# A change to a kernel

A Trainium2 kernel in raw Bass. Each change is traced through the code before it is run; then its result is given, and at the end why.

## The inputs

From the reference program:

~~~python
D_MODEL = 1024
BATCH = 1
SEQ = 512
DEPTH = 2
HG_HEADS = 4
HG_DIM = 128
HG_WIDTH = HG_HEADS * HG_DIM
HG_CHUNK = 64
NSA_HEADS = 8
NSA_KV_HEADS = 2
NSA_GROUP = NSA_HEADS // NSA_KV_HEADS
NSA_DIM = 64
NSA_WIDTH = NSA_HEADS * NSA_DIM
NSA_KV_WIDTH = NSA_KV_HEADS * NSA_DIM
CMP_LEN = 32
CMP_STRIDE = 16
CMP_HIDDEN = 256
SLC_LEN = 64
SLC_TOP = 16
SLC_QBLOCK = 32
WINDOW = 512
SWA_QBLOCK = 128
N_BRANCH = 3
MIX_WIDTH = HG_WIDTH + NSA_WIDTH
D_FF = ((8 * D_MODEL + 3 * 256 - 1) // (3 * 256)) * 256
ROPE_THETA = 10000.0
RMS_EPS = 1e-6
NEG = -1e30
FORCED_SCORE = 1e9
IN_SPLITS = (HG_WIDTH, HG_WIDTH, HG_WIDTH, HG_WIDTH, NSA_WIDTH,
             NSA_KV_WIDTH, NSA_KV_WIDTH, NSA_KV_WIDTH, NSA_KV_WIDTH, NSA_KV_WIDTH, NSA_KV_WIDTH,
             NSA_HEADS * N_BRANCH)
IN_WIDTH = sum(IN_SPLITS)
IN_SPLIT_POINTS = tuple(int(v) for v in np.cumsum(IN_SPLITS)[:-1])
DEPTH_2 = 1
HEAD_DIM = 64
FOX_HEADS = 8
FOX_WIDTH = FOX_HEADS * HEAD_DIM
DIFF_HEADS = 4
def setup_inputs(seed=0):
    out = dict(first_inputs(seed))
    for name, value in second_inputs(seed + 1).items():
        if name != "x":
            out[name + "_2"] = value
    return out
def setup_inputs(seed=0):
    import zlib
    import numpy as np
    out = dict(_drawn_inputs(seed))
    spreads = {}
    factors = {'hg_lb_logits': 5.621,
     'q_gain': 4.261,
     'k_gain': 4.115,
     'cmp_pe_k': 3.168,
     'g_mix_2': 3.455,
     'b_fgate_2': 4.58,
     'lambda_q2_2': 3.255,
     'lambda_k2_2': 8.0,
     'g_diff_sub_2': 7.875,
     'g_cross_2': 8.0,
     'g_mem_2': 8.0,
     'g_ffn_2': 2.915,
     'b_group_2': 8.0,
     'b_expert_2': 8.0,
     'g_final_2': 2.757}
    for name, (base, spread) in spreads.items():
        noise = np.random.default_rng([zlib.crc32(name.encode()), seed]).standard_normal(out[name].shape)
        drawn = base * np.exp(spread * noise) if base else spread * noise
        out[name] = __import__('jax').numpy.asarray(drawn.astype(out[name].dtype))
    for name, factor in factors.items():
        out[name] = (out[name] * factor).astype(out[name].dtype)
    return out
~~~

## The kernel

This version passes the check below. Parts that the changes do not touch are left out, as marked.

~~~python
from contextlib import ExitStack
import numpy as np
import concourse.bass as bass
from concourse import mybir
F32 = mybir.dt.float32
F32R = mybir.dt.float32r
BF16 = mybir.dt.bfloat16
I32 = mybir.dt.int32
ALU = mybir.AluOpType
ACT = mybir.ActivationFunctionType
AX = mybir.AxisListType
P = 128
T = 512
D = 1024
KO = D // P
QT = T // P
DEPTH = 2
HEADS = 8
CMP_N = (T - 32) // 16 + 1
FF = 2816
FFC = FF // P
RING = 4
MEM = 256
NEXP = 32
OVER = 7
NEG = -1e30
T_HF, T_HQ, T_HG = 0, 4, 8
T_NQ = 12
T_C = 18
T_HI = 20
T_V = 24
T_CMP = 26
T_WO = 34
T_FFI = 42
T_FFO = 86
T_LAYER = 108
B_FQ, B_FK, B_FV, B_DQ, B_DK, B_DV, B_CK, B_CV = 0, 4, 8, 12, 16, 20, 24, 26
B_GA, B_AB, B_WO, B_CQ, B_CO, B_TILES = 28, 44, 52, 60, 62, 64
NTILES = DEPTH * T_LAYER + B_TILES
C_MIX, C_FFN, C_GN, C_QG, C_KG, C_PE, C_LB, NCOL = 0, 8, 16, 17, 18, 21, 85, 93
ARENA = 20480
LEVELS = 7
MISC = 8 * 24 + 2 * 2 * 64
M_MIX, M_MEM, M_CROSS, M_FFN, M_SUB, M_FREQ, M_BF, M_WF, M_LAM, M_WGE, M_BGE, M_IOTA, M_E, M_P, M_Q, M_END = (
    0, 8, 16, 24, 32, 33, 34, 35, 99, 355, 643, 679, 807, 839, 840, 848)
OVB = OVER + 1
NBLK = NEXP + OVB + 2
EMPTY = 8192.0
K_ONES, K_BEFORE, K_TID = (2 + QT) * P, (3 + QT) * P, (4 + QT) * P
K_GRAM = K_TID + 8
TWO_PI = 2 * np.pi
ROPES = 7
EV = dict(
    tile=T_LAYER,
    whi=T_LAYER, split=T_LAYER,
    sq=16, sqsum=9, rstd=2, xr=8, xh=16, xn=16,
    xs=30, xsh=FFC,
    res=14, h=16,
    params=2,
    evac=20,
# ... lines 61 to 71 left out
CREDIT = dict(tile=RING, evac=2, rrstd=1, rope=1, h=8, act=2)
def build(nc, ring_w, xT_in, cols_in, misc_in, tabs_in, masks_in, par_in, sel_in, pos_in, memT_in, gfin_in,
          w_gate, w_up, w_down, hm_dram, y_dram, out):
    ctx = ExitStack()
    with ctx:
        def sb(name, shape, dt=F32):
            return ctx.enter_context(nc.sbuf_tensor(name, shape, dt))
        PS = ctx.enter_context(nc.psum_tensor("PS", [P, 8, 512], F32))
        xT = sb("xT", [P, KO, T])
        def aliased(dt, *shapes):
            with ExitStack() as scope:
                return [scope.enter_context(nc.sbuf_tensor(name, shape, dt)) for name, shape in shapes]
        xh, xl = aliased(F32R, ("xh", [P, KO, T]), ("xl", [P, KO, T]))
        xraw = sb("xraw", [P, 2 * KO * T])
        xn = xraw[:, 0:KO * T].rearrange("p (a b) -> p a b", b=T)
# ... lines 87 to 90 left out
        whi = sb("whi", [P, 2, 1024], F32R)
# ... lines 92 to 110 left out
        def at_(off, *shape):
            n = int(np.prod(shape))
            assert off + n <= ARENA, (off, n)
            v = arena[:, off:off + n]
            if len(shape) == 2:
                v = v.rearrange("p (a b) -> p a b", b=shape[1])
            elif len(shape) == 3:
                v = v.rearrange("p (a b c) -> p a b c", b=shape[1], c=shape[2])
            elif len(shape) == 4:
                v = v.rearrange("p (a b c d) -> p a b c d", b=shape[1], c=shape[2], d=shape[3])
            return v
# ... lines 122 to 127 left out
        AT = at_(13824, 16, P)
# ... lines 129 to 131 left out
        VC = at_(19968, 2, 4, 64)
        E = at_(0, LEVELS, T)
# ... lines 134 to 143 left out
        LOADED = dict(G=8192, U=12288, D=16384)
        HIGH = dict(G=arena_r[:, 0:4096], U=arena_r[:, 4096:8192], D=xl[:, :, :].rearrange("p a b -> p (a b)"))
        def loaded(w, k):
            return arena[:, LOADED[w] + 1024 * k:LOADED[w] + 1024 * k + 1024]
        def high(w, k):
            return HIGH[w][:, 1024 * k:1024 * k + 1024]
        def low(w, k):
            return arena_r[:, LOADED[w] + 1024 * k:LOADED[w] + 1024 * k + 1024]
# ... lines 152 to 174 left out
        DB = ekb[:, :, :].rearrange("p (v a) (g s) -> p v a g s", a=2, g=2)
# ... lines 176 to 186 left out
        sems = {k: ctx.enter_context(nc.semaphore(k)) for k in EV}
        slot = [ctx.enter_context(nc.semaphore(f"slot{i}")) for i in range(RING)]
        s_in = ctx.enter_context(nc.semaphore("s_in"))
        s_tab = ctx.enter_context(nc.semaphore("s_tab"))
        s_out = ctx.enter_context(nc.semaphore("s_out"))
        s_pre = ctx.enter_context(nc.semaphore("s_pre"))
        a_ch = ctx.enter_context(nc.semaphore("a_ch"))
        v_ch = ctx.enter_context(nc.semaphore("v_ch"))
        g_ch = ctx.enter_context(nc.semaphore("g_ch"))
        NIN = 4
# ... lines 197 to 225 left out
        MS = {k: ctx.enter_context(nc.semaphore("m_" + k)) for k in (
# ... lines 227 to 229 left out
        MS.update({k: [ctx.enter_context(nc.semaphore(f"m_{k}{u}")) for u in range(n)]
                   for k, n in (("xg", 2), ("wG", 2), ("wU", 2), ("wD", 2), ("yd", 2), ("yg", QT))})
        def lin(i, u, mult=1, c=0):
            v = i * (2 * mult) + (u * mult + c)
            return max(v, 0) if isinstance(v, int) else v
        def dma_of(i, u):
            v = (i + u // 2) * 16 + 16
            return max(v, 0) if isinstance(v, int) else v
        def blocks(eng, body, first, end):
            body(first // 2, 0, False, True)
            body(first // 2, 1, True, True)
            with eng.Fori(first // 2 + 1, end // 2 - 1) as i:
                body(i, 0, True, True)
                body(i, 1, True, True)
            body(end // 2 - 1, 0, True, True)
            body(end // 2 - 1, 1, True, False)
        def overflow(eng):
            return eng.If(eng.value_load(ovi[0:1, 8:9], min_val=0, max_val=OVER) > 0)
        def nth(name, l, n):
            return l * EV[name] + (n + CREDIT.get(name, 0))
        def nsa_items():
            items = []
            for qt in range(QT):
# ... lines 253 to 261 left out
                for br in range(2):
                    for h in range(HEADS):
# ... lines 264 to 269 left out
                        full[br].append(dict(kind="full", n=n, sc=sc, nb=qt + 1, pv=pv,
                                             L=Lt[:, qt % 2, 8 + 8 * br + h:9 + 8 * br + h]))
# ... lines 272 to 281 left out
        def causal_item(kind, qt, q, kk, pv, L, extra=()):
            n = P * (qt + 1)
            sc = [(0, n, q, kk)] + list(extra) + [(n - P, n, ident_b, causal_b)]
            return dict(kind=kind, n=n, sc=sc, nb=qt + 1, pv=pv, L=L)
# ... lines 286 to 305 left out
                def mixes(q):
                    s = slice(q * P, q * P + P)
                    return [dict(kind="mix", mixn=2 * q + 1, nb=4, src=ftmp[:, 0, :], dst=slice(0, 4), cols=s),
                            dict(kind="mix", mixn=2 * q + 2, nb=4, src=ftmp[:, 1, :], dst=slice(4, 8), cols=s,
                                 sub=True)]
# ... lines 311 to 325 left out
                def mix(q):
                    return dict(kind="mix", mixn=8 + q + 1, nb=2, src=ftmp[:, 0, 0:256], dst=coT[:, :, q * P:q * P + P])
# ... lines 328 to 350 left out
        NSA = nsa_items()
        BL2 = block2_items()
        CROSS = cross_items(64, 72)
        LAG_T, LAG_V = 3, 4
# ... lines 355 to 361 left out
            def load_tiles(first, end):
                with sp.Fori(first // RING, end // RING) as i:
                    for s in range(RING):
                        sp.wait_ge(sems["tile"], i * RING + (s + 1))
                        sp.dma_start(ring[:, s, :], ring_w[i * RING + s]).then_inc(slot[s], 16)
# ... lines 367 to 375 left out
            def load(w, i, u, e):
                for h in range(2):
                    sp.wait_ge(MS["use" + w], lin(i, u, 2, h - 1))
                    src = {"G": w_gate, "U": w_up, "D": w_down}[w][e]
                    lo = LOADED[w] + 2048 * h
                    sp.dma_start(arena[:, lo:lo + 2048], src[:, 2048 * h:2048 * h + 2048]).then_inc(MS["w" + w][h], 16)
            def feed(i, u, expert, prev, next_):
                if prev:
                    load("U", i, u, expert(0))
                    if prev != "first":
                        load("D", i, u - 1, expert(-1))
                if next_:
                    load("G", i, u + 1, expert(1))
            def first_loads(i, e):
                for w in "GUD":
                    load(w, i, 0, e)
# ... lines 392 to 421 left out
        def _(pool):
            def split(base, t):
                pool.wait_ge(slot[t % RING], base * (16 // RING) + 16 * (t // RING + 1))
                pool.wait_ge(sems["tile"], base + (t - 1 + RING))
                pool.sem_inc(g_ch, 1)
                nc.gpsimd.tensor_scalar(whi[:, t % 2, :], ring[:, t % RING, :], 1.0, 0.0, ALU.mult, ALU.add
                                        ).then_inc(sems["whi"], 1)
                pool.wait_ge(sems["whi"], base + (t + 1))
                nc.gpsimd.tensor_tensor(wlo[:, t % RING, :], ring[:, t % RING, :], whi[:, t % 2, :], ALU.subtract
                                        ).then_inc(sems["split"], 1)
            def unsplit(base, t):
                pool.wait_ge(slot[t % RING], base * (16 // RING) + 16 * (t // RING + 1))
                pool.wait_ge(sems["split"], base + t)
                pool.sem_inc(sems["whi"], 1)
                pool.sem_inc(sems["split"], 1)
            def decayed(l, h, half):
                if half == 0:
                    pool.wait_ge(sems["eexp"], nth("eexp", l, h + 1))
                    pool.wait_ge(sems["evac"], nth("evac", l, 5 + h))
                for j in range(LEVELS)[4 * half:4 * half + 4]:
                    w = 64 >> j
# ... lines 443 to 469 left out
            def gather(i, u):
                pool.wait_ge(MS["xt"], lin(i, u, 1, -1))
                pool.sem_inc(MS["go"], 1)
                nc.gpsimd.tensor_copy(idxi[:, u % 2:u % 2 + 1], tabx[:, i * 2 + u, :]).then_inc(MS["gx"], 1)
                pool.wait_ge(MS["gx"], lin(i, u, 1, 1))
                pool.sem_inc(MS["go"], 1)
                pool.indirect_dma_start(xg[u % 2], None, hm_dram, bass.IndirectOffsetOnAxis(
                    ap=idxi[:, u % 2:u % 2 + 1], axis=0), bounds_check=T - 1, oob_is_err=False
                    ).then_inc(MS["xg"][u % 2], 16)
            def scatter(i, u):
                pool.wait_ge(MS["yea"], lin(i, u, 1, 1))
                pool.wait_ge(MS["yev"], lin(i, u, 1, 1))
                pool.sem_inc(MS["go"], 1)
                nc.gpsimd.tensor_copy(idyi[:, u % 2:u % 2 + 1], taby[:, i * 2 + u, :]).then_inc(MS["gy"], 1)
                pool.wait_ge(MS["gy"], lin(i, u, 1, 1))
                pool.sem_inc(MS["go"], 1)
                pool.indirect_dma_start(y_dram.rearrange("k q p d -> (k q p) d"), bass.IndirectOffsetOnAxis(
                    ap=idyi[:, u % 2:u % 2 + 1], axis=0), ysb[u % 2], None, bounds_check=2 * T - 1, oob_is_err=False
                    ).then_inc(MS["yd"][u % 2], 16)
# ... lines 489 to 492 left out
            def moe_g(i, u, prev, next_):
                gather(i, u + 2)
                if prev:
                    scatter(i, u - 1)
# ... lines 497 to 506 left out
        def _(act_e):
            def ln_exp_tables():
                if tables["set"] != "ln exp":
                    act_e.preload_act_table_set("natural_log_exp_and_others")
                tables["set"] = "ln exp"
            tables = {"set": None}
            def norm_rstd(l, n, hn, m, src=xT, w=T, bank=0):
                ln_exp_tables()
                for c in range(KO):
# ... lines 516 to 520 left out
                    nc.scalar.activation(sq2[:, c % 2, 0:w], src[:, c, :], ACT.Square).then_inc(sems["sq"], 1)
                act_e.wait_ge(sems["sqsum"], nth("sqsum", l, 8 * n + 8))
                nc.scalar.activation(lnb[:, 0:w], PS[:, bank, 0:w], ACT.Ln, bias=eps[:, 0:1]).then_inc(a_ch, 1)
                act_e.wait_ge(a_ch, a_step())
                nc.scalar.activation(rstd[:, 0:w], lnb[:, 0:w], ACT.Exp, scale=-0.5).then_inc(sems["rstd"], 1)
                if m is not None:
                    for c in range(KO):
                        act_e.wait_ge(sems["xr"], nth("xr", l, 8 * m + c + 1))
                        nc.scalar.activation(xh[:, c, :], xr[:, c, :], ACT.Identity).then_inc(sems["xh"], 1)
            def late_norm(l):
                ln_exp_tables()
                for c in range(KO):
                    act_e.wait_ge(sems["h"], nth("h", l, c + 1))
                    nc.scalar.activation(xh[:, c, :], xT[:, c, :], ACT.Identity, scale=lcol[:, C_FFN + c:C_FFN + c + 1]
                                         ).then_inc(sems["xh"], 1)
                    nc.scalar.activation(sq8[:, c, :], xT[:, c, :], ACT.Square).then_inc(sems["sq"], 1)
                act_e.wait_ge(sems["sqsum"], nth("sqsum", l, 9))
                nc.scalar.activation(lnb[:, :], PS[:, 4, :], ACT.Ln, bias=eps[:, 0:1]).then_inc(a_ch, 1)
                act_e.wait_ge(a_ch, a_step())
                nc.scalar.activation(rstd[:, :], lnb[:, :], ACT.Exp, scale=-0.5).then_inc(sems["rstd"], 1)
            ch = {"base": 0, "n": 0}
            def a_step():
                ch["n"] += 1
                return ch["base"] + ch["n"]
            def head_squares(l, h):
                if h >= 2:
                    act_e.wait_ge(sems["hst"], nth("hst", l, h - 1))
                nc.scalar.activation(sq2[:, h % 2, :], mixT[:, h, :], ACT.Square).then_inc(sems["hsq"], 1)
            def rope_evac(l, r, src, n):
                if r >= 2:
                    act_e.wait_ge(sems["qn"], nth("qn", l, r - 1))
                gain = lcol[:, C_QG:C_QG + 1] if r < 4 else lcol[:, C_KG + (r - 3) % 3:C_KG + (r - 3) % 3 + 1]
                nc.scalar.activation(qg[:, r % 2, 0:n], src, ACT.Identity, scale=gain)
                return nc.scalar.activation(sq2[:, r % 2, 0:n], src, ACT.Square)
            def evac(l, t):
                act_e.wait_ge(sems["tile"], nth("tile", l, tile_of(t) + 1))
                src = PS[:, t % 2, :]
                if t < 12:
# ... lines 559 to 567 left out
                else:
                    ins = nc.scalar.activation(craw[:, t - 18, :], src, ACT.Identity)
                ins.then_inc(sems["evac"], 1)
            def step(l, kind, i):
                if kind == "norm" and i == 1:
# ... lines 573 to 669 left out
                    def body(j):
                        for u in range(2):
                            act_e.wait_ge(sems["scaled"], l * (2 * FFC) + j * 4 + (2 * u + 1))
                            act_e.wait_ge(sems["act"], l * FFC + j * 2 + (u + 1))
                            nc.scalar.activation(sq2[:, u, :], ftmp[:, u, :], ACT.Silu).then_inc(sems["silu"], 1)
# ... lines 675 to 677 left out
            def step2(kind, i):
# ... lines 679 to 688 left out
                elif kind == "feat":
                    act_e.wait_ge(sems["tile"], nth("tile", l, tile2_of(i) + 1))
                    src = PS[:, i % 2, :]
                    if i < 4:
# ... lines 693 to 695 left out
                    elif i < 16:
                        r = i - 8
                        act_e.wait_ge(sems["rope"], nth("rope", l, max(r - 1, 0)))
                        ins = nc.scalar.activation(qnb[:, r % 2, :], src, ACT.Identity, scale=0.125 if r < 4 else 1.0)
                    elif i < 18:
# ... lines 701 to 704 left out
                    else:
                        ins = nc.scalar.activation(cqT[:, i - 34, :], src, ACT.Identity, scale=0.125)
                    ins.then_inc(sems["evac"], 1)
                elif kind == "flog":
                    act_e.wait_ge(sems["fl"], nth("fl", 0, 1))
# ... lines 710 to 778 left out
            def highs(w, i, u):
                for k in range(4):
                    act_e.wait_ge(MS["w" + w][k // 2], lin(i, u, 16, 16))
                    nc.scalar.activation(high(w, k), loaded(w, k), ACT.Identity).then_inc(MS["high" + w], 1)
            highs("G", 0, 0)
            act_e.wait_ge(MS["lgT"], 1)
# ... lines 785 to 799 left out
            def xgt_a(i, u):
                act_e.wait_ge(MS["xt"], lin(i, u, 1, 1))
                act_e.wait_ge(MS["useU"], lin(i, u, 2, -2))
                nc.scalar.activation(xgT[u % 2][0], PS[:, 0:2, :].rearrange("p c (a b) -> p (c a) b", b=P),
                                     ACT.Identity).then_inc(MS["xea"], 1)
            def silu(i, u):
                act_e.wait_ge(MS["useG"], lin(i, u, 2, 2))
                act_e.wait_ge(MS["hm"], lin(i, u, 1, 0))
                nc.scalar.activation(hsilu, PS[:, 2, :], ACT.Silu).then_inc(MS["sl"], 1)
            def ht_copy(i, u):
                act_e.wait_ge(MS["ht"], lin(i, u, 1, 1))
                act_e.wait_ge(MS["useD"], lin(i, u, 2, -2))
                nc.scalar.activation(hT[u % 2][0], PS[:, 4, :].rearrange("p (a b) -> p a b", b=P), ACT.Identity
                                     ).then_inc(MS["he"], 1)
            def y_a(i, u):
                act_e.wait_ge(MS["useD"], lin(i, u, 2, 2))
                act_e.wait_ge(MS["yd"][(u - 2) % 2], dma_of(i, u - 2))
                nc.scalar.activation(ysb[u % 2][:, 0:T], PS[:, 5, :], ACT.Identity).then_inc(MS["yea"], 1)
            def moe_a(i, u, prev, next_):
                xgt_a(i, u + 1)
                if prev:
                    ht_copy(i, u - 1)
                highs("U", i, u)
                if prev:
                    highs("D", i, u - 1)
                silu(i, u)
                if next_:
                    highs("G", i, u + 1)
                if prev:
                    y_a(i, u - 1)
            def last_a(i):
                ht_copy(i, 1)
                highs("D", i, 1)
                y_a(i, 1)
# ... lines 834 to 851 left out
        def _(v):
            ch = {"base": 0, "n": 0}
            def v_step():
                ch["n"] += 1
                return ch["base"] + ch["n"]
            def low_parts(l, m):
                for c in range(KO):
                    v.wait_ge(sems["xh"], nth("xh", l, 8 * m + c + 1))
                    nc.vector.tensor_tensor(xl[:, c, :], xr[:, c, :], xh[:, c, :], ALU.subtract
                                            ).then_inc(sems["xn"], 1)
            def stream(l, k, tile, value, buf=None):
                buf = k % 2 if buf is None else buf
                v.wait_ge(sems["tile"], tile)
                nc.vector.tensor_copy(xs[:, buf, 0, :], value).then_inc(v_ch, 1)
                v.wait_ge(v_ch, v_step())
                nc.vector.tensor_tensor(xs[:, buf, 1, :], value, xs[:, buf, 0, :], ALU.subtract
                                        ).then_inc(sems["xs"], 1)
            def step(l, kind, i):
# ... lines 870 to 885 left out
                elif kind == "gate_h":
                    v.wait_ge(sems["evac"], nth("evac", l, i + 1))
                    nc.vector.tensor_scalar(ftmp[:, i % 2, :], kT[:, i, :], lcol[:, C_LB + 4 + i:C_LB + 5 + i],
                                                  lcol[:, C_LB + i:C_LB + i + 1], ALU.mult, ALU.add).then_inc(v_ch, 1)
# ... lines 890 to 958 left out
                    v.wait_ge(sems["evac"], nth("evac", l, 19 + i))
# ... lines 960 to 976 left out
                    v.wait_ge(sems["evac"], nth("evac", l, 12))
# ... lines 978 to 1120 left out
                        v.wait_ge(sems["evac"], nth("evac", l, 34))
# ... lines 1122 to 1138 left out
            def by_head(x, d):
                return x.rearrange("p (h d) -> p h d", d=d)
# ... lines 1141 to 1161 left out
            def block2_rest(l, qt):
                v.wait_ge(sems["msr"], nth("msr", 0, qt + 1))
                nc.vector.tensor_tensor(by_head(ftmp[:, 1, :], P), by_head(oa[:, 0, :], P),
                                        small[:, 8:12].unsqueeze(2).broadcast_to([P, 4, P]), ALU.mult
                                        ).then_inc(sems["mixtok"], 1)
                v.wait_ge(sems["mixtok"], nth("mixtok", l, 2 * qt + 2))
            def cross_combine(l, qt):
                nc.vector.reciprocal(Rc[:, 0:4], Lt[:, qt % 2, 0:4]).then_inc(v_ch, 1)
                v.wait_ge(v_ch, v_step())
                nc.vector.tensor_tensor(by_head(ftmp[:, 0, 0:256], 64), by_head(PS[:, 5, 0:256], 64),
                                              Rc[:, 0:4].unsqueeze(2).broadcast_to([P, 4, 64]), ALU.mult
                                              ).then_inc(v_ch, 1)
                v.wait_ge(v_ch, v_step())
                nc.vector.sem_inc(sems["mixtok"], 1)
                nc.vector.sem_inc(sems["ofree"], 1)
            def residual(l, n, last_tile, late=None):
                def low(c):
                    v.wait_ge(sems["xh"], nth("xh", l, late[0] + c + 1))
                    nc.vector.scalar_tensor_tensor(out=xl[:, c, :], in0=xT[:, c, :], scalar=late[1][:, c:c + 1],
                                                   in1=xh[:, c, :], op0=ALU.mult, op1=ALU.subtract
                                                   ).then_inc(sems["xn"], 1)
                for c in range(KO):
                    if c < 7:
                        v.wait_ge(sems["res"], nth("res", l, 7 * n + c + 1))
# ... lines 1186 to 1216 left out
            def attend(l, items, combine):
                for s in range(len(items) + LAG_V):
                    it = items[s] if s < len(items) else None
                    if it and it["kind"] != "mix":
# ... lines 1221 to 1224 left out
                        if it["kind"] == "cmp":
                            if "t3" in it:
                                v.wait_ge(sems["tr"], nth("tr", l, it["t3"] + 1))
                            scores = PS[:, k % 3, 0:P].rearrange("p (h n) -> p h n", n=32)
                            nc.vector.tensor_reduce(nmx[:, k % 4, :], scores, AX.X, ALU.max).then_inc(v_ch, 1)
                            v.wait_ge(v_ch, v_step())
                            nc.vector.tensor_tensor(
# ... lines 1232 to 1273 left out
            def small_parts(value, n):
                nc.vector.tensor_copy(wsm[:, 0, 0:n], value).then_inc(v_ch, 1)
                v.wait_ge(v_ch, v_step())
                nc.vector.tensor_tensor(wsm[:, 1, 0:n], value, wsm[:, 0, 0:n], ALU.subtract).then_inc(v_ch, 1)
                v.wait_ge(v_ch, v_step())
# ... lines 1279 to 1295 left out
            v.sem_inc(sems["evac"], 2)
# ... lines 1297 to 1317 left out
            E_ = par[:, M_E:M_E + NEXP]
            def over(x, shape):
                return (x.unsqueeze(2) if x.shape[1] == shape[0] and shape[0] != shape[1] else x.unsqueeze(1)
                        ).broadcast_to([P, *shape])
# ... lines 1322 to 1326 left out
            def lows(w, i, u):
                for k in range(4):
                    v.wait_ge(MS["high" + w], lin(i, u, 4, k + 1))
                    tt(low(w, k), loaded(w, k), high(w, k), ALU.subtract).then_inc(MS["low" + w], 1)
            lows("G", 0, 0)
            v.wait_ge(MS["lg"], 1)
            tt(lg[:, :, :], PS[:, 1, 0:144].rearrange("p (q e) -> p q e", e=36),
                     over(par[:, M_BGE:M_BGE + 36], (QT, 36)), ALU.add).then_inc(v_ch, 1)
            v.wait_ge(v_ch, v_step())
            red(gm, g4, AX.X, ALU.max).then_inc(v_ch, 1)
            v.wait_ge(v_ch, v_step())
            ge = rt[:, 0:16].rearrange("p (q g) -> p q g", g=4)
# ... lines 1339 to 1346 left out
            v.wait_ge(v_ch, v_step())
            red(prm, pri, AX.X, ALU.max).then_inc(v_ch, 1)
            v.wait_ge(v_ch, v_step())
            tt(goh, pri, prm.unsqueeze(2).broadcast_to([P, 4, 4]), ALU.is_equal).then_inc(v_ch, 1)
# ... lines 1351 to 1358 left out
            def bc(x):
                return x.unsqueeze(2).broadcast_to([P, QT, NEXP])
            def row(x):
                return x.unsqueeze(1).broadcast_to([P, QT, NEXP])
            def first_best(vmax, oh):
                red(vmax, em[:, :, :], AX.X, ALU.max).then_inc(v_ch, 1)
                v.wait_ge(v_ch, v_step())
                tt(tmpe[:, :, :], em[:, :, :], bc(vmax), ALU.is_equal).then_inc(v_ch, 1)
                v.wait_ge(v_ch, v_step())
                tt(tmpe[:, :, :], tmpe[:, :, :], row(desc), ALU.mult).then_inc(v_ch, 1)
                v.wait_ge(v_ch, v_step())
                red(prm, tmpe[:, :, :], AX.X, ALU.max).then_inc(v_ch, 1)
                v.wait_ge(v_ch, v_step())
                tt(oh[:, :, :], tmpe[:, :, :], bc(prm), ALU.is_equal).then_inc(v_ch, 1)
                v.wait_ge(v_ch, v_step())
# ... lines 1374 to 1453 left out
            def er(x):
                return x.unsqueeze(1).broadcast_to([P, 8, NEXP])
# ... lines 1456 to 1484 left out
            def xgt_v(i, u):
                v.wait_ge(MS["xea"], lin(i, u, 1, 1))
                tt(xgT[u % 2][1], PS[:, 0:2, :].rearrange("p c (a b) -> p (c a) b", b=P), xgT[u % 2][0], ALU.subtract
                   ).then_inc(MS["xev"], 1)
            def ht_low(i, u):
                v.wait_ge(MS["he"], lin(i, u, 1, 1))
                tt(hT[u % 2][1], PS[:, 4, :].rearrange("p (a b) -> p a b", b=P), hT[u % 2][0], ALU.subtract
                   ).then_inc(MS["hl"], 1)
            def hidden(i, u):
                v.wait_ge(MS["sl"], lin(i, u, 1, 1))
                v.wait_ge(MS["useU"], lin(i, u, 2, 2))
                v.wait_ge(MS["ht"], lin(i, u, 1, -1))
                tt(hsb[u % 2], hsilu, PS[:, 3, :], ALU.mult).then_inc(MS["hm"], 1)
            def y_v(i, u):
                v.wait_ge(MS["useD"], lin(i, u, 2, 2))
                v.wait_ge(MS["yd"][(u - 2) % 2], dma_of(i, u - 2))
                nc.vector.tensor_copy(ysb[u % 2][:, T:D], PS[:, 6, :]).then_inc(MS["yev"], 1)
            def moe_v(i, u, prev, next_):
                xgt_v(i, u + 1)
                if prev:
                    ht_low(i, u - 1)
                lows("U", i, u)
                if prev:
                    lows("D", i, u - 1)
                hidden(i, u)
                if next_:
                    lows("G", i, u + 1)
                if prev:
                    y_v(i, u - 1)
            def last_v(i):
                ht_low(i, 1)
                lows("D", i, 1)
                y_v(i, 1)
# ... lines 1518 to 1532 left out
                nc.vector.scalar_tensor_tensor(out=y1, in0=y2, scalar=wts[:, 1, qt:qt + 1], in1=y1,
                                               op0=ALU.mult, op1=ALU.add).then_inc(MS["fa"], 1)
            for qt in range(QT):
                v.wait_ge(MS["fs"], qt + 1)
                nc.vector.scalar_tensor_tensor(out=yg[2 * qt], in0=yg[2 * qt], scalar=small[:, 8 + qt:9 + qt],
                                               in1=gfin, op0=ALU.mult, op1=ALU.mult).then_inc(MS["ff"], 1)
        @block.tensor
        def _(pe):
            mm = nc.tensor.matmul
            def mm3(out, a, b, start, stop):
                mm(out, a[0], b[0], start=start, stop=False)
                mm(out, a[0], b[1], start=False, stop=False)
                return mm(out, a[1], b[0], start=False, stop=stop)
            def weights(t, cols):
                return whi[:, t % 2, cols], wlo[:, t % RING, cols]
            def feature_major(l, out, t, wait, wait_low=None):
                if wait is None:
                    for c in range(KO):
                        ins = mm3(out, weights(t, slice(c * P, c * P + P)), (xh[:, c, :], xl[:, c, :]),
                                  start=(c == 0), stop=(c == 7))
                    return ins
                for c in range(KO):
                    pe.wait_ge(sems["xh"], nth("xh", l, wait + c + 1))
                    for w in weights(t, slice(c * P, c * P + P)):
                        mm(out, w, xh[:, c, :], start=(c == 0 and w.name == whi.name), stop=False)
                for c in range(KO):
                    pe.wait_ge(sems["xn"], nth("xn", l, (wait if wait_low is None else wait_low) + c + 1))
                    ins = mm(out, whi[:, t % 2, c * P:c * P + P], xl[:, c, :], start=False, stop=(c == 7))
                return ins
            def step(l, kind, i):
                if kind == "norm" and i == 0:
                    for c in range(EARLY, KO):
                        square_sum(l, i, c)
                elif kind == "feat":
                    t = tile_of(i)
                    pe.wait_ge(sems["split"], nth("split", l, t + 1))
                    pe.wait_ge(sems["evac"], nth("evac", l, i - 1))
                    feature_major(l, PS[:, i % 2, :], t, 0 if i == 0 else None).then_inc(sems["tile"], 1)
                elif kind == "hi":
                    if i == 0:
                        pe.wait_ge(sems["at"], nth("at", l, 16))
                    pe.wait_ge(sems["split"], nth("split", l, T_HI + i + 1))
                    for k in range(2):
                        ko = 2 * i + k
                        for st in range(4):
                            ins = mm3(PS[:, 2 + st, :], [x[:, ko, st * P:st * P + P] for x in (xh, xl)],
                                      weights(T_HI + i, slice(k * T, k * T + T)), start=(ko == 0), stop=(ko == 7))
                    ins.then_inc(sems["tile"], 1)
                elif kind == "v":
                    if i == 0:
                        pe.wait_ge(sems["vh"], nth("vh", l, 2))
                    pe.wait_ge(sems["split"], nth("split", l, T_V + i + 1))
                    for k in range(4):
                        ko = 4 * i + k
# ... lines 1587 to 1607 left out
                elif kind == "rs":
                    n = T if i < 6 else CMP_N
                    if i < 6:
                        pe.wait_ge(sems["evac"], nth("evac", l, 12 + i + 1))
                    else:
                        pe.wait_ge(sems["kce"], nth("kce", l, 1))
                    pe.wait_ge(sems["rrstd"], nth("rrstd", l, i))
                    dst = PS[:, 6, 0:n] if i < 6 else PS[:, 1, 256:256 + n]
                    mm(dst, ones_64, sq2[:, i % 2, 0:n], start=True, stop=True).then_inc(sems["stat"], 1)
                elif kind == "rr":
                    n = T if i < 6 else CMP_N
                    pe.wait_ge(sems["qn"], nth("qn", l, i + 1))
                    pe.wait_ge(sems["rope"], nth("rope", l, i))
                    dst = PS[:, 7, 0:n] if i < 6 else PS[:, 1, 384:384 + n]
                    mm(dst, rotm, qnb[:, i % 2, 0:n], start=True, stop=True).then_inc(sems["rot"], 1)
                elif kind == "gatem":
                    pe.wait_ge(sems["evac"], nth("evac", l, 19))
                    for c in range(KO):
                        ins = mm3(PS[:, 0, :], [wsm[:, j, 24 * c:24 * c + P] for j in range(2)],
# ... lines 1627 to 1633 left out
                elif kind == "cmph":
                    if i == 0:
                        pe.wait_ge(sems["evac"], nth("evac", l, 20))
                    else:
                        pe.wait_ge(sems["gates"], nth("gates", l, 1))
                    pe.wait_ge(sems["dbuild"], nth("dbuild", l, i + 1))
                    for pr in range(16):
                        t = T_CMP + 4 * i + pr // 4
                        if pr % 4 == 0:
                            pe.wait_ge(sems["split"], nth("split", l, t + 1))
                        part, j = pr // 8, pr % 8
                        rhs = DB[:, i, :, :, :].rearrange("p a g (s j) -> p (a g) s j", j=8)[
# ... lines 1646 to 1698 left out
                elif kind == "hn":
# ... lines 1700 to 1702 left out
                    if i >= 2:
                        pe.wait_ge(sems["hrs"], nth("hrs", l, i - 1))
                    mm(PS[:, 2 + i % 2, :], ones_h, sq2[:, i % 2, :], start=True, stop=True).then_inc(sems["hst"], 1)
                elif kind == "attention":
                    pe.wait_ge(s_tab, 32)
# ... lines 1708 to 1712 left out
                    pe.wait_ge(sems["rope"], nth("rope", l, 7))
                    attend(l, NSA)
                elif kind == "wout":
                    pe.wait_ge(sems["hn"], nth("hn", l, 4))
                    pe.wait_ge(sems["p"], nth("p", l, EV["p"]))
                    pe.wait_ge(sems["pt"], nth("pt", l, EV["pt"] - 1))
                    kouter(l, T_WO, T_WO, 0, True, False, range(4), 1)
                    turn_mix(l, NSA[-1])
                    pe.wait_ge(sems["ofree"], nth("ofree", l, 12))
                    kouter(l, T_WO, T_WO, 0, True, False, range(5, 8), 1)
                    pe.wait_ge(sems["pt"], nth("pt", l, EV["pt"]))
                    kouter(l, T_WO, T_WO, 0, True, False, (4,), 1).then_inc(sems["tile"], 1)
                    for k in range(1, 8):
                        kouter(l, T_WO + k, T_WO + k, k, False, k == 7, buf=(k + 1) % 2)
                elif kind == "ffn":
                    for u in range(4):
                        pe.wait_ge(sems["split"], nth("split", l, T_FFI + u + 1))
                        feature_major(l, PS[:, u, :], T_FFI + u, 8 if u == 0 else None).then_inc(sems["tile"], 1)
                        if u == 1:
                            pe.wait_ge(sems["sqadd"], nth("sqadd", l, 1))
                            mm(PS[:, 4, :], ones_d, sq8[:, 0, :], start=True, stop=True).then_inc(sems["sqsum"], 1)
                    with pe.Fori(1, FFC // 2) as j:
                        for u in range(4):
                            t = T_FFI + u
                            pe.wait_ge(sems["split"], l * T_LAYER + j * 4 + (t + 1))
                            if u % 2 == 0:
                                pe.wait_ge(sems["act"], l * FFC + j * 2 + (u // 2 + 1))
                            feature_major(l, PS[:, u, :], t, None).then_inc(sems["tile"], 1)
                    pe.wait_ge(sems["act"], nth("act", l, FFC))
                    kouter(l, T_FFO, T_FFO, 8, True, False)
                    with pe.Fori(0, 5) as j:
                        for u in range(4):
                            t = T_FFO + 1 + u
                            pe.wait_ge(sems["split"], l * T_LAYER + j * 4 + (t + 1))
                            pe.wait_ge(sems["xs"], l * EV["xs"] + j * 4 + (8 + 2 + u))
                            kouter(l, None, t, 9 + u, False, False)
                    kouter(l, T_FFO + FFC - 1, T_FFO + FFC - 1, 8 + FFC - 1, False, (l + 1, 0))
            def step2(kind, i):
                l = DEPTH
                if kind == "norm":
                    n, w = NORMS2[i][0], MEM if i == 1 else T
                    if i == 1:
                        pe.wait_ge(sems["fls"], nth("fls", 0, 1))
                    for c in range(0 if i == 1 else EARLY, KO):
                        square_sum(l, n, c, 6 if i == 1 else 0, w)
                elif kind == "feat":
                    t = tile2_of(i)
                    pe.wait_ge(sems["split"], nth("split", l, t + 1))
                    pe.wait_ge(sems["evac"], nth("evac", l, i - 1))
                    if i in (16, 17):
                        for c in range(KO):
                            pe.wait_ge(sems["xn"], nth("xn", l, 8 + c + 1))
                            ins = mm(PS[:, i % 2, 0:MEM], ring[:, t % RING, c * P:c * P + P], memn[:, c, :],
                                     start=(c == 0), stop=(c == 7))
                    else:
                        ins = feature_major(l, PS[:, i % 2, :], t, {0: 0, 34: 8}.get(i), {0: 0, 34: 16}.get(i))
                    ins.then_inc(sems["tile"], 1)
                elif kind == "flog":
                    for c in range(KO):
                        ins = mm3(PS[:, 6, :], [wsm[:, j, 8 * c:8 * c + P] for j in range(2)],
                                  (xh[:, c, :], xl[:, c, :]), start=(c == 0), stop=(c == 7))
                    ins.then_inc(sems["fl"], 1)
                elif kind == "tok":
                    t0, nt, _, sem = TOK2[i]
                    if i == 1:
                        pe.wait_ge(sems["fv"], nth("fv", 0, 4))
                    if i == 2:
                        pe.wait_ge(sems["dv"], nth("dv", 0, 4))
                        pe.wait_ge(sems["xn"], nth("xn", l, 16))
                    n, w = (4, T) if sem != "cv" else (2, MEM)
                    per = 1024 // w
                    for q in range(nt):
                        pe.wait_ge(sems["split"], nth("split", l, t0 + q + 1))
                        for k in range(per):
                            ko = per * q + k
# ... lines 1788 to 1796 left out
                elif kind == "rr":
                    pe.wait_ge(sems["evac"], nth("evac", l, 8 + i + 1))
                    pe.wait_ge(sems["rope"], nth("rope", l, i))
                    mm(PS[:, 7, :], rotm, qnb[:, i % 2, :], start=True, stop=True).then_inc(sems["rot"], 1)
                elif kind == "attention":
                    pe.wait_ge(sems["evac"], nth("evac", l, 34))
                    pe.wait_ge(sems["cv"], nth("cv", 0, 2))
                    pe.wait_ge(sems["nck"], nth("nck", 0, 1))
# ... lines 1805 to 1808 left out
                elif kind == "cross":
                    pe.wait_ge(sems["evac"], nth("evac", l, 36))
                    attend(l, CROSS)
                elif kind == "merge":
                    pe.wait_ge(sems["pt"], nth("pt", l, 72))
                    pe.wait_ge(sems["p"], nth("p", l, 64))
                    for c in range(8):
                        pe.wait_ge(sems["split"], nth("split", l, B_AB + c + 1))
                        if c >= 2:
                            pe.wait_ge(sems["mrg"], nth("mrg", 0, c - 1))
# ... lines 1819 to 1823 left out
                elif kind == "kouter":
# ... lines 1825 to 1828 left out
                    else:
# ... lines 1830 to 1832 left out
                        for k in range(2):
                            kouter(l, B_CO + k, B_CO + k, 8 + k, k == 0, k == 1 and (l, 3))
            def square_sum(l, n, c, bank=0, w=T):
                pe.wait_ge(sems["sq"], nth("sq", l, 8 * n + c + 1))
                mm(PS[:, bank, 0:w], ones_d, sq2[:, c % 2, 0:w], start=(c == 0), stop=(c == 7)
                   ).then_inc(sems["sqsum"], 1)
            def kouter(l, wait_t, t, k, first, last, chunks=range(8), buf=None):
                if wait_t is not None:
                    pe.wait_ge(sems["split"], nth("split", l, wait_t + 1))
                    pe.wait_ge(sems["xs"], nth("xs", l, k + 1))
                buf = k % 2 if buf is None else buf
                for c in chunks:
                    ins = mm3(PS[:, c, :], weights(t, slice(c * P, c * P + P)), (xs[:, buf, 0, :], xs[:, buf, 1, :]),
                              start=first, stop=bool(last))
                    if len(chunks) < 8:
                        continue
                    if c == 7:
                        ins.then_inc(sems["tile"], 1)
                    elif last:
                        ins.then_inc(sems["res"], 1)
                    if isinstance(last, tuple) and c >= KO - EARLY:
                        square_sum(*last, c - (KO - EARLY))
                return ins
            def turn_mix(l, it):
                t = it["t"]
                pe.wait_ge(sems["mixtok"], nth("mixtok", l, it["mixn"]))
                for b in range(it["nb"]):
                    ins = nc.tensor.transpose(PS[:, 3 + t % 2, b * P:b * P + P], it["src"][:, b * P:b * P + P], ident)
                ins.then_inc(sems["tr"], 1)
# ... lines 1862 to 1907 left out
            for c in range(KO):
                pe.wait_ge(sems["xn"], nth("xn", DEPTH, 24 + c + 1))
                ins = mm(PS[0:36, 0, :], par[:, M_WGE + 36 * c:M_WGE + 36 * c + 36], xn[:, c, :],
                         start=(c == 0), stop=(c == 7))
# ... lines 1912 to 1939 left out
            def turn_x(i, u):
                pe.wait_ge(MS["xg"][u % 2], dma_of(i, u))
                pe.wait_ge(MS["xev"], lin(i, u, 1, 0))
                for c in range(KO):
                    ins = nc.tensor.transpose(PS[:, c // 4, (c % 4) * P:(c % 4) * P + P],
                                              xg[u % 2][:, c * P:c * P + P], ident)
                ins.then_inc(MS["xt"], 1)
            def gate_up(w, bank, free, i, u):
                pe.wait_ge(MS["xev"], lin(i, u, 1, 1))
                pe.wait_ge(MS[free], lin(i, u, 1, 0))
                for k in range(4):
                    pe.wait_ge(MS["low" + w], lin(i, u, 4, k + 1))
                    for c in (2 * k, 2 * k + 1):
                        of = slice(T * (c % 2), T * (c % 2) + T)
                        ins = mm3(PS[:, bank, :], [x[:, c, :] for x in xgT[u % 2]],
                                  (high(w, k)[:, of], low(w, k)[:, of]),
                                  start=(c == 0), stop=(c == 7))
                    if k % 2:
                        ins.then_inc(MS["use" + w], 1)
            def turn_h(i, u):
                pe.wait_ge(MS["hm"], lin(i, u, 1, 1))
                pe.wait_ge(MS["hl"], lin(i, u, 1, 0))
                for c in range(4):
                    ins = nc.tensor.transpose(PS[:, 4, c * P:c * P + P], hsb[u % 2][:, c * P:c * P + P], ident)
                ins.then_inc(MS["ht"], 1)
# ... lines 1965 to 1977 left out
            def moe_p(i, u, prev, next_):
                turn_x(i, u + 1)
                if prev:
                    turn_h(i, u - 1)
                gate_up("G", 2, "sl", i, u)
                gate_up("U", 3, "hm", i, u)
                if prev:
                    down(i, u - 1)
# ... lines 1986 to 1990 left out
            with overflow(pe):
                blocks(pe, moe_p, NEXP, NEXP + OVB)
                turn_h((NEXP + OVB) // 2 - 1, 1)
                down((NEXP + OVB) // 2 - 1, 1)
def tile_of(t):
    return t
def steps(text):
    return [(w.rstrip("0123456789"), int(w[len(w.rstrip("0123456789")):])) for w in text.split()]
PE_STEPS = steps(
# ... lines 2000 to 2004 left out
ACT_STEPS = steps(
# ... lines 2006 to 2009 left out
DVE_STEPS = steps(
# ... lines 2011 to 2013 left out
    "state2 hn0 hn1 hn2 hn3 rs6 cmpo0 rr6 attention0 wout0 norm1 ffn0")
def tile2_of(f):
    return f if f < 8 else f + 4 if f < 16 else f + 8 if f < 18 else f + 10 if f < 34 else B_CQ + f - 34
NORMS2 = [(0, 0, 0), (1, None, None), (2, 1, 1), (3, 2, None)]
# ... lines 2018 to 2027 left out
EARLY = 5
PARAMS2_AT = 204
DECAYED_AT = [7, 9, 13, 13, 17, 17, 20, 20]
A_CH = 2 + ROPES + 4
V_CH = 61 + 2 + 8 + 12 + 6
def lhs_tile(w):
    return w.reshape(KO, P, -1).transpose(1, 0, 2)
# ... lines 2035 to 2101 left out
def layer_columns(a):
    out = np.zeros((P, DEPTH, NCOL), np.float32)
    for l in range(DEPTH):
# ... lines 2105 to 2107 left out
        out[:, l, C_QG] = np.tile(a["q_gain"][l], 2)
        for j, br in enumerate((1, 2, 0)):
            out[:, l, C_KG + (j + 1) % 3] = np.tile(a["k_gain"][l][br], 2)
# ... lines 2111 to 2115 left out
def misc_weights(a):
    out = np.zeros((P, DEPTH, MISC), np.float32)
    for l in range(DEPTH):
        out[:, l, 0:192] = lhs_tile(a["w_in"][l][:, 3328:3352]).reshape(P, 192)
        out[:, l, 192:320] = a["cmp_w2_k"][l].reshape(2, P, 64).transpose(1, 0, 2).reshape(P, P)
        out[:, l, 320:448] = a["cmp_w2_v"][l].reshape(2, P, 64).transpose(1, 0, 2).reshape(P, P)
    return out
def expert_rows(w):
    n = w.shape[1] // P
    return np.ascontiguousarray(w.reshape(NEXP, n, P, -1).transpose(0, 2, 1, 3)).reshape(NEXP, P, 4096)
# ... lines 2126 to 2160 left out
def kernel(**inputs):
# ... lines 2162 to 2182 left out
    aps = {k: nc.dram_tensor(k, x.shape, mybir.dt.from_np(x.dtype), kind="ExternalInput").ap()
           for k, x in arrays.items()}
    hm_dram = nc.dram_tensor("hm_dram", (T, D), F32, kind="Internal").ap()
    y_dram = nc.dram_tensor("y_dram", (2, QT, P, D), F32, kind="Internal").ap()
    out = nc.dram_tensor("out", (QT, P, D), F32, kind="ExternalOutput").ap()
# ... lines 2188 to 2191 left out
~~~

## The check

Each version is built for the chip and then run in the instruction-level simulator with its race detector on. The run must end, and the outputs must be finite and agree with the reference within bounds. A version can fail by a data race, a semaphore race, a deadlock, NaN or inf, wrong values, a read of memory that it has not written, or a refusal by the build. The simulator fills memory that was never written with NaN and refuses most reads of bytes that still belong to an earlier tile. The race detector takes semaphore waits and drains, with what follows from them, as order. Queue order serves between TensorE's matmuls and transposes, except in the row-tile case below; on another engine it does not order a compute instruction's write after an earlier compute instruction's read, whatever the distance. It also counts as data races, when nothing orders them, two engines on one PSUM bank and 32-partition quadrant, reads included; two matmuls from different row tiles of one tiling mode into one bank and quadrant; and two Pool instructions in which different Q7 cores both read or both write the same 16 partitions, the cores being counted from each operand's start partition. A wait on an engine's compute instruction covers its earlier compute instructions. Most reads of SBUF or PSUM bytes last written under another tensor's name are refused, padding included.

## Change 1, to the kernel above

~~~diff
--- before.py
+++ after.py
@@ -533,6 +533,7 @@
                     act_e.wait_ge(sems["h"], nth("h", l, c + 1))
                     nc.scalar.activation(xh[:, c, :], xT[:, c, :], ACT.Identity, scale=lcol[:, C_FFN + c:C_FFN + c + 1]
                                          ).then_inc(sems["xh"], 1)
+                for c in range(KO):
                     nc.scalar.activation(sq8[:, c, :], xT[:, c, :], ACT.Square).then_inc(sems["sq"], 1)
                 act_e.wait_ge(sems["sqsum"], nth("sqsum", l, 9))
                 nc.scalar.activation(lnb[:, :], PS[:, 4, :], ACT.Ln, bias=eps[:, 0:1]).then_inc(a_ch, 1)
@@ -1545,29 +1546,38 @@
                 return mm(out, a[1], b[0], start=False, stop=stop)
             def weights(t, cols):
                 return whi[:, t % 2, cols], wlo[:, t % RING, cols]
-            def feature_major(l, out, t, wait, wait_low=None):
-                if wait is None:
-                    for c in range(KO):
-                        ins = mm3(out, weights(t, slice(c * P, c * P + P)), (xh[:, c, :], xl[:, c, :]),
-                                  start=(c == 0), stop=(c == 7))
-                    return ins
+            def feature_major(out, t):
                 for c in range(KO):
-                    pe.wait_ge(sems["xh"], nth("xh", l, wait + c + 1))
-                    for w in weights(t, slice(c * P, c * P + P)):
-                        mm(out, w, xh[:, c, :], start=(c == 0 and w.name == whi.name), stop=False)
+                    ins = mm3(out, weights(t, slice(c * P, c * P + P)), (xh[:, c, :], xl[:, c, :]),
+                              start=(c == 0), stop=(c == 7))
+                return ins
+            def first_pair(l, bank, t, high, low):
+                for j in range(2):
+                    pe.wait_ge(sems["split"], nth("split", l, t + j + 1))
                 for c in range(KO):
-                    pe.wait_ge(sems["xn"], nth("xn", l, (wait if wait_low is None else wait_low) + c + 1))
-                    ins = mm(out, whi[:, t % 2, c * P:c * P + P], xl[:, c, :], start=False, stop=(c == 7))
-                return ins
+                    pe.wait_ge(sems["xh"], nth("xh", l, high + c + 1))
+                    for j in range(2):
+                        for w in weights(t + j, slice(c * P, c * P + P)):
+                            mm(PS[:, bank + j, :], w, xh[:, c, :], start=(c == 0 and w.name == whi.name), stop=False)
+                for c in range(KO):
+                    pe.wait_ge(sems["xn"], nth("xn", l, low + c + 1))
+                    for j in range(2):
+                        ins = mm(PS[:, bank + j, :], whi[:, (t + j) % 2, c * P:c * P + P], xl[:, c, :],
+                                 start=False, stop=(c == 7))
+                        if c == 7:
+                            ins.then_inc(sems["tile"], 1)
             def step(l, kind, i):
                 if kind == "norm" and i == 0:
                     for c in range(EARLY, KO):
                         square_sum(l, i, c)
-                elif kind == "feat":
+                elif kind == "feat" and i == 0:
+                    pe.wait_ge(sems["evac"], nth("evac", l, 0))
+                    first_pair(l, 0, tile_of(0), 0, 0)
+                elif kind == "feat" and i > 1:
                     t = tile_of(i)
                     pe.wait_ge(sems["split"], nth("split", l, t + 1))
                     pe.wait_ge(sems["evac"], nth("evac", l, i - 1))
-                    feature_major(l, PS[:, i % 2, :], t, 0 if i == 0 else None).then_inc(sems["tile"], 1)
+                    feature_major(PS[:, i % 2, :], t).then_inc(sems["tile"], 1)
                 elif kind == "hi":
                     if i == 0:
                         pe.wait_ge(sems["at"], nth("at", l, 16))
@@ -1725,10 +1735,11 @@
                     for k in range(1, 8):
                         kouter(l, T_WO + k, T_WO + k, k, False, k == 7, buf=(k + 1) % 2)
                 elif kind == "ffn":
-                    for u in range(4):
+                    first_pair(l, 0, T_FFI, 8, 8)
+                    for u in range(2, 4):
                         pe.wait_ge(sems["split"], nth("split", l, T_FFI + u + 1))
-                        feature_major(l, PS[:, u, :], T_FFI + u, 8 if u == 0 else None).then_inc(sems["tile"], 1)
-                        if u == 1:
+                        feature_major(PS[:, u, :], T_FFI + u).then_inc(sems["tile"], 1)
+                        if u == 2:
                             pe.wait_ge(sems["sqadd"], nth("sqadd", l, 1))
                             mm(PS[:, 4, :], ones_d, sq8[:, 0, :], start=True, stop=True).then_inc(sems["sqsum"], 1)
                     with pe.Fori(1, FFC // 2) as j:
@@ -1737,7 +1748,7 @@
                             pe.wait_ge(sems["split"], l * T_LAYER + j * 4 + (t + 1))
                             if u % 2 == 0:
                                 pe.wait_ge(sems["act"], l * FFC + j * 2 + (u // 2 + 1))
-                            feature_major(l, PS[:, u, :], t, None).then_inc(sems["tile"], 1)
+                            feature_major(PS[:, u, :], t).then_inc(sems["tile"], 1)
                     pe.wait_ge(sems["act"], nth("act", l, FFC))
                     kouter(l, T_FFO, T_FFO, 8, True, False)
                     with pe.Fori(0, 5) as j:
@@ -1755,7 +1766,10 @@
                         pe.wait_ge(sems["fls"], nth("fls", 0, 1))
                     for c in range(0 if i == 1 else EARLY, KO):
                         square_sum(l, n, c, 6 if i == 1 else 0, w)
-                elif kind == "feat":
+                elif kind == "feat" and i in (0, 34):
+                    pe.wait_ge(sems["evac"], nth("evac", l, i))
+                    first_pair(l, 0, tile2_of(i), *((0, 0) if i == 0 else (8, 16)))
+                elif kind == "feat" and i not in (1, 35):
                     t = tile2_of(i)
                     pe.wait_ge(sems["split"], nth("split", l, t + 1))
                     pe.wait_ge(sems["evac"], nth("evac", l, i - 1))
@@ -1765,7 +1779,7 @@
                             ins = mm(PS[:, i % 2, 0:MEM], ring[:, t % RING, c * P:c * P + P], memn[:, c, :],
                                      start=(c == 0), stop=(c == 7))
                     else:
-                        ins = feature_major(l, PS[:, i % 2, :], t, {0: 0, 34: 8}.get(i), {0: 0, 34: 16}.get(i))
+                        ins = feature_major(PS[:, i % 2, :], t)
                     ins.then_inc(sems["tile"], 1)
                 elif kind == "flog":
                     for c in range(KO):
~~~

### Trace

1. The hunks in order.
   - `late_norm`: the loop is split, so ACT writes all eight `xh` chunks first and then all eight `sq8` squares (semaphores `xh`, `sq`).
   - PE helpers: `feature_major` loses its waits. The new `first_pair` does two tiles into banks `bank` and `bank+1`, waiting on `split`, `xh` and `xn`, and increments `tile` twice.
   - `step` "feat": item 0 does tiles 0 and 1 into banks 0 and 1, and item 1 becomes empty.
   - "ffn": tiles 42 and 43 go through `first_pair(l, 0, T_FFI, 8, 8)`. Units 2 and 3 follow, and the bank 4 square sum moves from u == 1 to u == 2.
   - The ffn loop only changes its call form.
   - `step2` "feat": items 0 and 34 use pairs, items 1 and 35 become empty, and the other calls change form.

2. `late_norm`. Can DVE starve because squares come late? ACT now waits for `h` up to c+1 = 8 before any `sq`. A cycle would need DVE to wait on `sq` before producing its last `h`. The DVE code that consumes `sq` and increments `sqadd` lies in omitted lines, so it supports no finding. On the visible side, the squares read `xT` and write `sq8`, whose eight slots are distinct. `Ln` still waits `sqsum` 9, after the PE matmul.

3. Weight slots in `first_pair`. Can both tiles be held at once? Take t = 42: `whi[:, 0]` with `wlo[:, 2]`, and tile 43: `whi[:, 1]` with `wlo[:, 3]`. `split(base, 43)` waits `tile` >= base + 43 - 1 + 4. With the credit of 4 that means 42 tiles finished, 0 to 41, all before the pair on PE. No circular wait arises. Split 44 overwrites `whi[:, 0]` after 43 finished tiles, that is, after the j = 0 matmul at c == 7, the last use of that slot. Split 45 overwrites slot 1 after the j = 1 increment. For t = 0 and t = 60 the parity is the same.

4. Accumulation flags. At c = 0 each bank gets `start=True` only with the `whi` operand, followed by `wlo`. The trips at c = 1..7 and the low pass have `start=False`. The two groups are in different 2 KiB banks, and the Trainium skill limits `first_mm` clearing to the bank × quadrants written. The interleaving of j therefore spoils no sum. Each bank still receives 8 × 3 products.

5. `tile` counts. Does a consumer see a tile early? j = 0 increments at its last matmul and j = 1 at its own: two increments, replacing one each from two calls. ACT `evac` of item 0 waits `tile_of(0) + 1` and reads bank 0 while PE finishes bank 1. These are different banks, so there is no collision.

6. Layer pair at feat 0. The old item 1 waited `evac` 0, and `first_pair` is preceded by `nth("evac", l, 0)`, so that wait is kept. Might bank 1 still hold a residual chunk of the previous layer? The first matmul waits `xh` 1. With `m` given, `xh` follows `xr`. The `xr` writer is not printed, but `norm_rstd` computes `rstd` only after `sqsum` for all eight chunks, so every chunk's residual was formed before `rstd`. That `xr` uses `rstd` is likely from the norm's structure but lies in unseen DVE lines. Nothing printed points to a fault here.

7. Block 2 pairs. Item 0 waits `evac` 0 and item 34 waits `evac` 34, the old second items' waits. Their high and low offsets are (0, 0) and (8, 16), as in the removed dictionaries. Norm sums precede these `xh` chunks as in step 6. Items 16 and 17 keep `memn` and their own branch.

8. The ffn pair. Which waits did the removed code put before the first write of bank 1? Old u = 0 wrote `PS[:, 0, :]`, waiting `xh` 9, 10, ..., 16 and then `xn` 9..16 before u = 1 began. So u = 1 wrote `PS[:, 1, :]` only after all eight `xh` chunks existed. The new code, at c = 0, runs

   `pe.wait_ge(sems["xh"], nth("xh", l, high + c + 1))`

   with high + c + 1 = 9, then j = 0 into bank 0, then j = 1 into bank 1 at once.

9. What does `xh` 9 prove? In `late_norm`, chunk c = 0 waits only `nth("h", l, 1)`. With the credit of 8 this is the first wout residual chunk. ACT then writes `xh[:, 0, :]` and increments. So `xh` 9 proves that DVE finished chunk 0.

10. What is in bank 1 then? `kouter(l, T_WO + k, ...)` writes `PS[:, c, :]` for c = 0..7. At k = 7 it increments `res` for each of chunks 0..6 and `tile` for chunk 7. `residual` goes `for c in range(KO)` and waits `nth("res", l, 7 * n + c + 1)` for c < 7, so chunk 1 is taken from bank 1 in trip c = 1, after trip 0. The exact DVE lines are omitted. The per-chunk `res` wait and the per-chunk `h` counts that ACT takes show the scheme: chunk 1's read is finished only by `h` 2, which ACT needs for `xh` 10.

11. Does another wait of PE cover that DVE read? The added `split` waits for 43 and 44 lead through Pool to `tile` 42, which PE itself incremented at the end of wout. The `res` increments go from PE to DVE, the wrong direction. `xn` 9 and later come only after all high matmuls. Thus at c = 0 PE may overwrite `PS[:, 1, :]` with `start=True` while DVE still has to read chunk 1. At c = 1 the wait for `xh` 10 would cover it, but two matmuls into bank 1 have already been issued. Bank 0 itself is covered by `h` 1.

12. Consequence. DVE's read and TensorE's write touch the same bytes, bank 1 and all four quadrants. The Trainium skill says hardware does not arbitrate this and raises `PSUM_COLLISION`. The detector needs only the missing order, not an overlap in time. It is met at layer 0's ffn, on the first pass.

13. Remaining place: the bank 4 sum moved behind u == 2. It comes after `xh` 16, so after `h` 8, and the wait `sqadd` 1 is retained. Units 2 and 3 write banks 2 and 3 after the whole pair, so their chunks are out of PSUM.

14. Weighing. Slots, counts, flags and the other three pairs hold on the lines shown. The ffn pair drops the order between the residual's read of bank 1 and the first product written there. The hidden DVE lines leave two doubts: an `h` that lags its read, or a `sq` wait that would deadlock. The likeliest result is a reported data race on PSUM bank 1 at the first ffn.

Verdict before the run: it fails with a data race (chance of passing: 14 in 100).

### Result

The version failed with a data race.

~~~text
PsumBankConflict: PSUM bank conflict (core 0): PE WRITE(PS) and the earlier DVE READ(PS) both use PSUM bank 1, partitions 0-31, and nothing orders them: the earlier instruction is DVE instruction #455 and engine PE is only synchronized with DVE instructions through #454.
Prior Instruction I-5239 : DVE TensorTensor wait:S[res]>=R[DVE_tmp_5236] out=[dt.float32@xT_set+512:[[4096, 128], [1, 512]]] in=[dt.float32@xT_set+512:[[4096, 128], [1, 512]], dt.float32@PS_set+512:[[4096, 128], [1, 512]]] op=AluOpType.add  update:S[h]++1
Current Instruction I-9886 :  PE Matmult out=[dt.float32@PS_set+512:[[4096, 128], [1, 512]]] in=[dt.float32r@xh_set:[[4096, 128], [1, 512]], dt.float32r@whi_set+1024:[[2048, 128], [1, 128]]] start_tensor_calc=True stop_tensor_calc=False tile_size=(128, 128) tile_position=(0, 0) 
~~~

## Trying a fix

Steps 8 to 11 found it. I-9886 is the j = 1 product at c == 0 (`whi_set+1024`, `PS_set+512`), after `xh` 9. I-5239, DVE #455, reads chunk 1 from bank 1; `xh` 9 covers only #454. The first bank 1 write needs `xh` 10, which follows `h` 2.

~~~diff
--- before.py
+++ after.py
@@ -1556,5 +1556,5 @@
                     pe.wait_ge(sems["split"], nth("split", l, t + j + 1))
                 for c in range(KO):
-                    pe.wait_ge(sems["xh"], nth("xh", l, high + c + 1))
+                    pe.wait_ge(sems["xh"], nth("xh", l, high + max(c + 1, 2)))
                     for j in range(2):
                         for w in weights(t + j, slice(c * P, c * P + P)):
~~~

At c == 0 the ffn pair now waits for `xh` 10. ACT reaches it only after `h` 2, which DVE raises with the bank 1 read, so both banks are free. PE has already issued every `res`, so the longer wait closes no cycle, and no count changes. The other pairs merely wait one chunk more. The remaining risk is a hidden `sq` wait on DVE, which could deadlock on the delayed squares; that seems unlikely. Chance of passing: 87 in 100.

The patched version passed the check.

The run confirms that waiting for `xh` 10 at c == 0 orders the first bank 1 product after DVE's read, and that the possible deadlock in left-out lines does not occur; the patched version was not run on a chip. The patch cures the fault. It gives up the start on `xh` 9 alone, and the other three pairs wait one chunk more although no run showed that they need it. No other printed place needs mending.

## Why change 1 failed

The deciding rule is the check's: two engines on one bank and quadrant need an order. Before the change, unit 1 followed unit 0, which had waited for all eight `xh` and `xn` chunks. The PSUM page of the Trainium skill says that such an overlap raises `PSUM_COLLISION` and returns wrong data; an early overwrite would also lose wout's sum for chunk 1. A chip could thus give wrong results; it was not run there.

The trace in hindsight. The forecast was right, by the right cause. Steps 8 to 11 decided it, and they hold.

Steps 2, 6 and 10 leaned on omitted lines of `residual` and the norm. The message confirms the DVE read and its `h` increment that step 10 inferred. The patched version settles the open doubts of steps 2 and 14: there is no deadlock on `sq` or `sqadd`. The other pairs pass too, but with the later wait at c = 0, so no run tested them with the shorter one to the end.

To carry over. When a change interleaves a second output bank into a loop with per-chunk waits, check that the first write of each bank is ordered after the last read of that bank by another engine, not only that of the first bank.
